# A change to a kernel

A Trainium2 kernel in raw Bass. Each change is traced through the code before it is run; then its result is given, and at the end why.

## The inputs

From the reference program:

~~~python
D_MODEL = 1024
BATCH = 1
SEQ = 256
DEPTH = 1
CHUNK = 64
N_META = 16
Q_BLOCK = 128
HEAD_DIM = 64
ROPE_DIM = HEAD_DIM // 4
ROPE_THETA = 500000.0
SB_HEADS = 8
DSA_HEADS = 8
KV_LATENT = 128
NOPE_DIM = HEAD_DIM - ROPE_DIM
IDX_HEADS = 8
IDX_DIM = 64
TOPK_MAX = 256
N_GROUPS = 4
EXP_PER_GROUP = 8
N_EXPERTS = N_GROUPS * EXP_PER_GROUP
TOP_E = 2
D_EXPERT = 512
EXPERT_BLOCK = 128
NORM_EPS = 1e-6
SB_W = SB_HEADS * HEAD_DIM
DSA_W = DSA_HEADS * HEAD_DIM
SPLITS = (SB_W, SB_W, SB_W, DSA_W, KV_LATENT, ROPE_DIM, IDX_HEADS * IDX_DIM, IDX_DIM, IDX_HEADS, D_MODEL, D_MODEL)
IN_WIDTH = 3 * SB_W + DSA_W + KV_LATENT + ROPE_DIM + IDX_HEADS * IDX_DIM + IDX_DIM + IDX_HEADS + 2 * D_MODEL
DEPTH_2 = 2
PAD = Q_BLOCK - N_META
N_A_LAYERS = DEPTH_2 // 2
N_B_LAYERS = DEPTH_2 - N_A_LAYERS
RMS_EPS = 1e-6
GN_EPS = 1e-5
ROPE_THETA_2 = 10000.0
MASK_VALUE = -1e30
RET_HEADS = 4
RET_QK_DIM = D_MODEL // RET_HEADS
RET_V_DIM = 2 * D_MODEL // RET_HEADS
MLA_HEADS = 8
def setup_inputs(seed=0):
    out = dict(first_inputs(seed))
    for name, value in second_inputs(seed + 1).items():
        if name != "x":
            out[name + "_2"] = value
    return out
def setup_inputs(seed=0):
    import zlib
    import numpy as np
    out = dict(_drawn_inputs(seed))
    spreads = {}
    factors = {'norm_ffn_g': 2.832,
     'b_group': 8.0,
     'b_router': 6.598,
     'norm_mix_g_2': 4.588,
     'norm_ffn_g_2': 4.977,
     'ret_gn_g_2': 8.0,
     'mla_norm_kv_g_2': 8.0,
     'mla_kv_a_norm_g_2': 8.0,
     'mla_q_a_norm_g_2': 8.0,
     'final_g_2': 2.786}
    for name, (base, spread) in spreads.items():
        noise = np.random.default_rng([zlib.crc32(name.encode()), seed]).standard_normal(out[name].shape)
        drawn = base * np.exp(spread * noise) if base else spread * noise
        out[name] = __import__('jax').numpy.asarray(drawn.astype(out[name].dtype))
    for name, factor in factors.items():
        out[name] = (out[name] * factor).astype(out[name].dtype)
    return out
~~~

## The kernel

This version passes the check below. Parts that the changes do not touch are left out, as marked.

~~~python
from contextlib import ExitStack
import numpy as np
import concourse.bass as bass
from concourse import mybir
F32 = mybir.dt.float32
F32R = mybir.dt.float32r
I32 = mybir.dt.int32
ALU = mybir.AluOpType
ACT = mybir.ActivationFunctionType
AX = mybir.AxisListType
P = 128
D = 1024
META = 16
SEQ = 256
T = META + SEQ
CHUNK = 64
KB = D // P
# ... lines 18 to 21 left out
NG, EPG = 4, 8
NE = NG * EPG
# ... lines 24 to 28 left out
ITEMS = NE + OVER
# ... lines 30 to 55 left out
FIRST_SLAB = {}
for _n, (_name, _b) in enumerate(SLABS):
    FIRST_SLAB.setdefault(_name, _n)
N_FIRST = FIRST_SLAB["ret_qk"]
# ... lines 60 to 100 left out
def program(nc, a, out):
# ... lines 102 to 106 left out
    WH = [place(f"wh{i}", [4096], base0 + 49152 + 16384 * i, F32R) for i in range(2)]
    WL = [place(f"wl{i}", [4096], base0 + 81920 + 16384 * i, F32R) for i in range(2)]
    RAWX = place("raw_x", [4096], base0 + 81920 + 16384)
# ... lines 110 to 115 left out
    H, ident, ones, rot, cosw, sinw, gains, rs = fixed.values()
# ... lines 117 to 121 left out
    def wl_of(n):
        return WL[n % 2] if n < N_FIRST else WL[(n + 1) % 2]
    def region(name, shape, off, dt=F32):
        assert R0 + off + 4 * int(np.prod(shape)) <= top, (name, R0 + off + 4 * int(np.prod(shape)) - top)
        return place(name, shape, R0 + off, dt)
    XPT += [region("expert_w6", [4096], 0), place("expert_w7", [4096], base0 + 98304),
            region("expert_w8", [4096], 55680)]
    B = 4 * T
    UH = region("UH", [KB, T], 0, F32R)
    UL = region("UL", [KB, T], 8 * B, F32R)
# ... lines 132 to 175 left out
    PERM = region("PERM", [NT, 2 * WIN], 17280)
# ... lines 177 to 184 left out
    DIAG = region("DIAG", [NT, 4, P], 29056)
# ... lines 186 to 198 left out
    TBL = region("TBL", [ITEMS + 1], ro, I32)
# ... lines 200 to 210 left out
    ST = [region(f"ST{i}", [3, T], 3264 * i) for i in range(2)]
    RO = [region("RO_even", [4, T], 6528), region("RO_odd", [4, T], 17408)]
    RSQ = [region("RSQ_even", [4, T], 10880), region("RSQ_odd", [4, T], 26112)]
    GRS = region("GRS", [T], 15232)
    RHI = region("RHI", [16, T], 59392, F32R)
    RLO = [region(f"RLO{h}", [4, T], 34816 + 6144 * h, F32R) for h in range(RH)]
# ... lines 217 to 227 stand in the diff
    NSQ = region("NSQ", [2, T], 77632)
    NACC = region("NACC", [T], 79808)
    ACC = region("ACC", [T], 80896)
    ACCQ = region("ACCQ", [T], 76544)
    RQS = region("RQS", [T], 82752)
    TH = region("TH", [FB, T], 17408, F32R)
# ... lines 234 to 260 left out
    with ExitStack() as ctx:
        def sem(name):
            return ctx.enter_context(nc.semaphore(name))
        PS = ctx.enter_context(nc.psum_tensor("PS", [P, 8, 512], F32))
        raw_full = [sem(f"raw_full{i}") for i in range(3)]
        lo_first = sem("lo_first")
        hi_done = sem("hi_done")
        lo_done = sem("lo_done")
        unit_done = sem("unit_done")
        freed = {"act": sem("freed_act"), "dve": sem("freed_dve")}
        act_step, dve_step, pool_step = sem("act_step"), sem("dve_step"), sem("pool_step")
        const_in, norm_in, h_in, h_in2, sb_in, bnd_in, dsa_in, moe_in, tab2_in, meta2_in, mla_in = (
            sem(x) for x in ("const_in", "norm_in", "h_in", "h_in2", "sb_in", "bnd_in", "dsa_in", "moe_in", "tab2_in", "meta2_in", "mla_in"))
        dec_in = [sem(f"dec_in{i}") for i in range(3)]
        sq_done, ssq_done, var_done, std_done, nrm_done, nhi_done, nlo_done = (
            sem(x) for x in ("sq_done", "ssq_done", "var_done", "std_done", "nrm_done", "nhi_done", "nlo_done"))
        rot_mm, rot_free, rot_done = sem("rot_mm"), sem("rot_free"), sem("rot_done")
        tt_mm, tt_done = sem("tt_mm"), sem("tt_done")
        gb_sig, sb_neg, sb_z, sb_l, sb_sp, sb_x, sb_e, sb_y, sb_yh, sb_yd = (
            sem(x) for x in ("gb_sig", "sb_neg", "sb_z", "sb_l", "sb_sp", "sb_x", "sb_e", "sb_y", "sb_yh", "sb_yd"))
        ix_mm, ix_relu, ix_used, ix_neg = sem("ix_mm"), sem("ix_relu"), sem("ix_used"), sem("ix_neg")
        kv_mm, kv_done, yb_mm, yb_done = sem("kv_mm"), sem("kv_done"), sem("yb_mm"), sem("yb_done")
        at_l, at_m, at_b, at_e, at_p, at_t, at_ca = (
            sem(x) for x in ("at_l", "at_m", "at_b", "at_e", "at_p", "at_t", "at_ca"))
        z_done, z_hi, z_lo = sem("z_done"), sem("z_hi"), sem("z_lo")
        rt_exp, rt_gd, rt_m = sem("rt_exp"), sem("rt_gd"), sem("rt_m")
        perm_done, tbl_done, ka_zero, diag_done = (
            sem(x) for x in ("perm_done", "tbl_done", "ka_zero", "diag_done"))
        xp_full = [sem(f"xp_full{i}") for i in range(9)]
        xd_done, xw_done, xh_done, xs_done, xt_done, xhid_done, xtr_done, xht_done, xy_done, xye_done, gt_done, xc_done = (
            sem(x) for x in ("xd_done", "xw_done", "xh_done", "xs_done", "xt_done", "xhid_done", "xtr_done",
                             "xht_done", "xy_done", "xye_done", "gt_done", "xc_done"))
        moe_hidden, moe_out, perm_half, dst_done, gt_half, slot_done = (
            sem(x) for x in ("moe_hidden", "moe_out", "perm_half", "dst_done", "gt_half", "slot_done"))
        rank_done, rank_free, rows_done, rows_read, xd_half, xw_half = (
            sem(x) for x in ("rank_done", "rank_free", "rows_done", "rows_read", "xd_half", "xw_half"))
# ... lines 297 to 303 stand in the diff
        rlo_last = sem("rlo_last")
        hi_piece, lo_piece = sem("hi_piece"), sem("lo_piece")
        acc_done, rs_done, col_mm, col_done, msq_done, xm_done, g2_done, h_new, f_gate, gate_t, hg_done, out_done = (
            sem(x) for x in ("acc_done", "rs_done", "col_mm", "col_done", "msq_done", "xm_done", "g2_done",
                             "h_new", "f_gate", "gate_t", "hg_done", "out_done"))
        f_sig, f_hi, f_lo = (sem(x) for x in ("f_sig", "f_hi", "f_lo"))
        stored = sem("stored")
# ... lines 311 to 315 left out
        def sbank(s):
            return PS[:, 4 + s, :]
# ... lines 318 to 324 left out
        def _(sp):
            def load(dst, src, s):
                sp.dma_start(dst, src).then_inc(s, 16)
            def slab(n):
                if n >= 3:
                    sp.wait_ge(lo_done, n - 2)
                if FIRST_SLAB["ret_v"] <= n - 3 < FIRST_SLAB["ret_gate"]:
                    sp.wait_ge(unit_done, UNIT0["rv"] + 3 * (n - 3 - FIRST_SLAB["ret_v"]) + 1)
                name, blocks = SLABS[n]
                load(raw(n)[:, 0:blocks * P], a[name][n - FIRST_SLAB[name]], raw_full[n % 3])
            load(H[:, 0:4, :], a["h_first"][:, 0:4, :], h_in)
            load(ones[:], a["c_ones"], norm_in)
            load(H[:, 4:8, :], a["h_first"][:, 4:8, :], h_in2)
            load(gains[:], a["gains"], norm_in)
            slab(0)
# ... lines 340 to 343 left out
            for n in (1, 2):
                slab(n)
# ... lines 346 to 348 left out
            for n in range(3, 11):
                slab(n)
            sp.wait_ge(rot_done, 10)
            load(BND[:], a["bound"], bnd_in)
            sp.wait_ge(unit_done, SLAB_UNITS[9])
# ... lines 354 to 356 left out
            slab(12)
            sp.wait_ge(sb_yd, PAIRS)
            slab(11)
            sp.wait_ge(yb_mm, 4)
            slab(13)
# ... lines 362 to 364 left out
            sp.wait_ge(unit_done, UNIT0["wo"])
            for name in ("RB", "DESC", "utri", "THR", "IOTA", "WRT", "EBASE", "SLOT"):
                load(small[name][:], a["m_" + name], moe_in)
            sp.wait_ge(lo_done, 12)
            load(XPT[2][:], a["w2"][1], xp_full[2])
            sp.wait_ge(lo_done, 13)
            load(XPT[0][:], a["w13"][1, 0], xp_full[0])
            sp.wait_ge(lo_done, 14)
            load(XPT[1][:], a["w13"][1, 1], xp_full[1])
            sp.wait_ge(unit_done, UNIT0["wo"] + 4)
            load(XPT[3][:], a["w13"][0, 0], xp_full[3])
            load(XPT[5][:], a["w2"][0], xp_full[5])
            sp.wait_ge(unit_done, UNIT0["wo"] + 8)
            load(XPT[4][:], a["w13"][0, 1], xp_full[4])
            sp.wait_ge(nrm_done, 16)
            load(H[:, :, 0:META], a["meta2"], meta2_in)
            load(XPT[6][:], a["w13"][2, 0], xp_full[6])
            load(XPT[7][:], a["w13"][2, 1], xp_full[7])
            sp.wait_ge(ssq_done, 2)
            load(XPT[8][:], a["w2"][2], xp_full[8])
            for e in (3, 4):
                s = e % 2
                sp.wait_ge(xh_done, e - 2)
# ... lines 388 to 393 stand in the diff
                for s in (1, 0):
                    e = sp.value_load(TBL[0:1, bass.ds(i + (2 - s), 1)], min_val=0, max_val=NE - 1)
                    sp.wait_ge(xh_done, i + (1 - s))
                    expert(e, s)
                    sp.wait_ge(xy_done, i + (1 - s))
                    load(XPT[3 * s + 2][:], a["w2"][e], xp_full[3 * s + 2])
            e = sp.value_load(TBL[0:1, bass.ds(items - 1, 1)], min_val=0, max_val=NE - 1)
            sp.wait_ge(xht_done, items)
# ... lines 402 to 415 stand in the diff
            decay(1)
            ahead = FIRST_SLAB["ret_o"] + 2
            for n in range(FIRST_SLAB["ret_gate"] + 1, ahead):
                slab(n)
            sp.wait_ge(gate_t, 16)
            decay(2)
            sp.wait_ge(st_done, 3)
            decay(3)
            for n in range(ahead, FIRST_SLAB["kv_c"]):
                slab(n)
# ... lines 426 to 428 left out
            for n in range(FIRST_SLAB["kv_c"], len(SLABS)):
                slab(n)
            for half in range(2):
                k = slice(4 * half, 4 * half + 4)
                sp.wait_ge(out_done, 4 * (half + 1))
                load(out[:, k, :], OUT[:, k, META:], stored)
            sp.wait_ge(stored, 32)
        @block.tensor
        def _(pe):
# ... lines 438 to 441 left out
            def product(g, n, at_, nk, xh, xl, ready={}, c0=0):
                bank_free(g)
                wh, wl = WH[n % 2], wl_of(n)
                for k in range(nk):
# ... lines 446 to 448 left out
                    for j, (w, x) in enumerate(((wh, xh), (wh, xl), (wl, xh))):
# ... lines 450 to 452 left out
            def slab_ready(n):
                pe.wait_ge(lo_done, n + 1)
            def token_major(g, n, nk, width, col, xh, xl, t0):
                bank_free(g)
                for k in range(nk):
                    c = k * width + col
                    for j, (x, w) in enumerate(((xh, WH[n % 2]), (xl, WH[n % 2]), (xh, wl_of(n)))):
# ... lines 460 to 462 left out
            def token_tail(g, n):
                bank_free(g)
                for k in range(KB):
                    j = k % 4
                    mm = pe.matmul(PS[32 * j:32 * j + 32, g % 4, 0:512], XT[:, k, :], raw(n)[:, 512 * k:512 * k + 512],
# ... lines 468 to 475 left out
            def norm_step(sq, k, nb, c0=0):
                summed[0] += 1
                pe.wait_ge(sq_done, summed[0])
# ... lines 479 to 484 left out
            def products_as_split(g, count, n, nk, xh, xl, parts, c0=0, before=lambda k: None):
                for u in range(count):
                    bank_free(g + u)
                wh, wl = WH[n % 2], wl_of(n)
# ... lines 489 to 500 left out
            def total(count, acc, bank, c0=0):
                pe.wait_ge(acc_done, count)
                pe.matmul(bank[:, c0:T], ones[:], acc[:, c0:], start=True, stop=True).then_inc(ssq_done, 1)
# ... lines 504 to 721 left out
            def routed(k):
# ... lines 723 to 736 left out
                pe.wait_ge(sq_done, summed[0])
# ... lines 738 to 744 left out
            for n in (12, 13):
                if n == 12:
                    slab_ready(n)
                for u in range(4):
                    m = 4 * (n - 12) + u
                    if 4 <= m < 7:
                        pe.wait_ge(lo_piece, 9 + u + 1)
# ... lines 752 to 827 left out
            def hidden(i, s, first=False):
                x, loads = buffers(i, s)
                pe.wait_ge(xht_done, i + (s + 1))
# ... lines 831 to 841 left out
                mm.then_inc(xh_done, 1)
# ... lines 843 to 846 left out
            def outputs(i, s):
                pe.wait_ge(xht_done, i + (s + 3))
                pe.wait_ge(xye_done, i + (s + 2))
# ... lines 850 to 857 left out
            def combine(i, s):
                pe.wait_ge(xye_done, i + (s + 3))
# ... lines 860 to 866 left out
            items = pe.value_load(TBL[0:1, ITEMS:ITEMS + 1], min_val=NE // 2, max_val=ITEMS // 2) * 2
# ... lines 868 to 877 left out
            pe.nop().then_inc(unit_done, 1)
# ... lines 879 to 892 left out
                outputs(i, 0)
                turned(i, 1)
                combine(i, 0)
                outputs(i, 1)
                combine(i, 1)
            expert_pair(2)
# ... lines 899 to 919 stand in the diff
                                           start=(k == 0 and j == 0), stop=(k == KB - 1 and j == 2))
                        if k == KB - 1:
                            mm.then_inc(unit_done, 1)
            def both_norms(k):
                pe.wait_ge(sq_done, 16 + k + 1)
                mm = pe.matmul(sbank(0)[:, META:T], G2[:, k, :], SQ3[:, k, META:], start=(k == 0), stop=(k == KB - 1))
                if k == KB - 1:
                    mm.then_inc(ssq_done, 1)
            pe.wait_ge(g2_done, 2)
# ... lines 929 to 952 stand in the diff
            for h in range(RH):
                slab_ready(n + h)
                if h == 0:
                    pe.wait_ge(xt_done, 1)
                token_tail(UNIT0["rv"] + 3 * h, n + h)
                for j, t0 in enumerate(TOK3[:2]):
                    token_major(UNIT0["rv"] + 3 * h + 1 + j, n + h, KB, 512, 0, *UT, t0)
            n = FIRST_SLAB["ret_gate"]
            def ret_scores(h):
                for j, (c, mk) in enumerate(KEY_COLS):
# ... lines 963 to 966 left out
                    if j == 2:
                        pe.wait_ge(rke_done, h + 1)
# ... lines 969 to 973 left out
            for h in range(4):
                slab_ready(n + h)
                if h == 3:
                    pe.wait_ge(rqk_done, 8)
# ... lines 978 to 981 left out
            def ret_out(k0, k1):
                g, n = UNIT0["rwo"], FIRST_SLAB["ret_o"]
                if k0 == 0:
                    slab_ready(n)
                    for u in range(2):
                        bank_free(g + u)
                for k in range(k0, k1):
# ... lines 989 to 993 left out
                    for u in range(2):
                        c = (16 * u + k) * P
                        for j, (w, x) in enumerate(((WH[n % 2], RHI[:, k, :]), (WH[n % 2], RLO[k // 4][:, k % 4, :]),
                                                    (wl_of(n), RHI[:, k, :]))):
# ... lines 998 to 1199 left out
            pe.wait_ge(acc_done, 49)
            pe.matmul(sbank(0)[:, META:T], ones[:], NACC[:, META:], start=True, stop=False)
            pe.wait_ge(sq_done, 16 + 50)
            pe.matmul(sbank(0)[:, META:T], ones[:], NSQ[:, 1, META:], start=False, stop=True).then_inc(ssq_done, 1)
        @block.scalar
        def _(act):
            steps = [0]
            def link(ins):
                steps[0] += 1
                ins.then_inc(act_step, 1)
                act.wait_ge(act_step, steps[0])
            def hi(n):
                act.wait_ge(raw_full[n % 3], 16 * (n // 3 + 1))
                if n >= 2:
                    act.wait_ge(unit_done, SLAB_UNITS[n - 2])
                w = SLABS[n][1] * P
                act.activation(WH[n % 2][:, 0:w], raw(n)[:, 0:w], ACT.Copy).then_inc(hi_done, 1)
# ... lines 1217 to 1220 left out
            def hi_part(n, q):
                if q == 0:
                    act.wait_ge(raw_full[n % 3], 16 * (n // 3 + 1))
                    act.wait_ge(unit_done, SLAB_UNITS[n - 2])
                w = SLABS[n][1] * P // 4
                c = slice(w * q, w * q + w)
                act.activation(WH[n % 2][:, c], raw(n)[:, c], ACT.Copy)\
                    .then_inc(hi_piece if q < 3 else hi_done, 1)
            def squares(dst, src, nb=1):
                act.activation(dst, src, ACT.Square).then_inc(sq_done, nb)
# ... lines 1231 to 1237 left out
            def scaled(dst, src, gain, k, c0=0):
                c = GAINS[gain] + k
                act.activation(dst, src, ACT.Copy, scale=gains[:, c:c + 1]).then_inc(nhi_done, 1)
            ring = [0]
            def ring_square(src, c0=0):
                j = ring[0]
                ring[0] += 1
                if j >= 2:
                    act.wait_ge(acc_done, 8 + j - 1)
                act.activation(NSQ[:, j % 2, c0:], src, ACT.Square).then_inc(sq_done, 1)
            def high(dst, src, nrm):
                act.wait_ge(nrm_done, nrm)
                act.activation(dst, src, ACT.Copy).then_inc(nhi_done, 1)
# ... lines 1251 to 1286 left out
            act.activation(SBNEG[:], SBM[:], ACT.Copy).then_inc(sb_neg, 1)
            act.activation(IDR[:], ident[:], ACT.Copy).then_inc(sb_neg, 1)
# ... lines 1289 to 1293 left out
            act.activation(WI[:], sbank(2)[:, 0:16].rearrange("p (t h) -> p t h", h=8), ACT.Copy).then_inc(tt_done, 1)
# ... lines 1295 to 1313 left out
            def sb_high(p):
                act.wait_ge(sb_y, p + 1)
                act.activation(YAH[:, p, META:], PS[:, p % 2, META:T], ACT.Copy).then_inc(sb_yh, 1)
            def expanded_keys(p, count):
                act.wait_ge(kv_mm, count)
                act.activation(KH[:, p, :], sbank(p)[:, 0:T], ACT.Copy).then_inc(kv_done, 1)
            def expanded_values(j, count):
                m = DSA_KEYS[j][1]
                act.wait_ge(kv_mm, count)
                act.activation(VH[0:m, j, :], value_bank(j)[0:m, :], ACT.Copy).then_inc(kv_done, 1)
            act.wait_ge(lo_done, 9)
# ... lines 1325 to 1345 left out
            act.wait_ge(lo_done, 11)
# ... lines 1347 to 1365 left out
            for i, (h, t) in enumerate(DSA_STEPS):
# ... lines 1367 to 1376 left out
                act.activation(pt[0:16, (3 + t) * P:(4 + t) * P], b[0:16, 2 * P:3 * P], ACT.Copy).then_inc(at_ca, 1)
# ... lines 1378 to 1381 left out
            for q in range(4):
                hi_part(12, q)
            for m in range(8):
                act.wait_ge(z_done, m + 1)
                act.activation(ZH[:, m, META:], ZT[:, m % 4, META:], ACT.Copy).then_inc(z_hi, 1)
            for q in range(4):
                hi_part(13, q)
            act.activation(small["ROOT"][:], ones[:, 0:1], ACT.Sqrt)
# ... lines 1390 to 1401 left out
            def window():
                act.activation(XW[:], sbank(0)[:, 0:2 * WIN * KB].rearrange("p (k w) -> p k w", k=KB), ACT.Copy)\
                    .then_inc(xw_done, 2)
            act.wait_ge(xd_half, 1)
            act.activation(XW[:, 0:4, :], sbank(0)[:, 0:8 * WIN].rearrange("p (k w) -> p k w", k=4), ACT.Copy)\
                .then_inc(xw_half, 1)
            act.wait_ge(xd_done, 2)
            act.activation(XW[:, 4:8, :], sbank(3)[:, 8 * WIN:16 * WIN].rearrange("p (k w) -> p k w", k=4), ACT.Copy)\
                .then_inc(xw_done, 2)
            act.wait_ge(tbl_done, 1)
            act.nop().then_inc(xye_done, 2)
            act.nop().then_inc(xht_done, 2)
            act.wait_ge(meta2_in, 16)
            act.activation(MSQ[:], H[:, :, 0:META], ACT.Square).then_inc(msq_done, 1)
            def gate(i, s):
                act.wait_ge(xh_done, i + (s + 1))
                act.activation(SG[s][:], PS[:, 5 + s, 0:P], ACT.Sigmoid).then_inc(xs_done, 1)
            def turned(i, s):
                act.wait_ge(xtr_done, i + (s + 1))
                act.activation(HT[s][:], PS[:, 5 + s, 2 * P:3 * P], ACT.Copy).then_inc(xht_done, 1)
            def outputs(i, s):
                act.wait_ge(xy_done, i + (s + 1))
                act.wait_ge(xc_done, i + (s + 1))
                act.activation(YS[s][:], PS[:, 7, 0:2 * P], ACT.Copy).then_inc(xye_done, 1)
            items = act.value_load(TBL[0:1, ITEMS:ITEMS + 1], min_val=NE // 2, max_val=ITEMS // 2) * 2
# ... lines 1427 to 1434 left out
            def expert_pair(i):
                gate(i, 0)
                gate(i, 1)
                act.wait_ge(xd_done, i + 4)
                window()
                turned(i, 0)
                outputs(i, 0)
# ... lines 1442 to 1459 stand in the diff
                hi(n + h + 2)
            act.wait_ge(col_mm, 1)
            act.activation(RCOL[:], sbank(3)[:, 0:4], ACT.Copy).then_inc(col_done, 1)
            act.wait_ge(col_done, 1)
            std(RS1, META)
            for h in range(RH):
# ... lines 1466 to 1468 left out
                hi(n + RH + h + 2)
            for s in range(4):
                for u in range(4):
                    j = 4 * s + u
                    act.wait_ge(freed["dve"], FREED[UNIT0["gate"] + j][1])
                    if j == 0:
                        act.wait_ge(rqk_done, 8)
# ... lines 1476 to 1478 left out
                hi(n + 2 * RH + s + 2)
# ... lines 1480 to 1489 left out
            for h in range(RH):
# ... lines 1491 to 1494 left out
                for v in range(4):
                    act.wait_ge(rn_done, 4 * h + v + 1)
                    act.activation(RHI[:, 4 * h + v, :], RSQ[h % 2][:, v, :], ACT.Copy).then_inc(rhi_done, 1)
            n = FIRST_SLAB["ret_o"]
            for s in range(4):
                for u in range(2):
# ... lines 1501 to 1503 left out
                    scaled(UH[:, m, :], H[:, m, :], "ffn0", m)
                    if s < 3 and u == 0:
                        hi(n + s + 2)
            def ffn(layer, c0=0):
                n = FIRST_SLAB[f"up{layer}"]
                hi(n + 1)
                std(c0=c0)
                f0 = FB * layer
                def high_hidden(p):
                    act.wait_ge(freed["dve"], FREED[UNIT0[f"up{layer}"] + 2 * p + 1][1])
                    act.activation(hidden_tiles(layer, p)[0][:, c0:], FU[p % 2][:, c0:], ACT.Copy).then_inc(f_hi, 1)
# ... lines 1515 to 1552 left out
            act.activation(RCOL[:], sbank(3)[:, 0:4], ACT.Copy).then_inc(col_done, 1)
# ... lines 1554 to 1572 left out
            for i, (h, t) in enumerate(MLA_STEPS):
# ... lines 1574 to 1579 left out
                if t == 0:
                    act.activation(pt[:, 0:P], b[:, 0:P], ACT.Copy)
                    act.activation(pt[0:16, 2 * P:3 * P], b[0:16, P:2 * P], ACT.Copy).then_inc(at_ca, 1)
                else:
                    act.activation(pt[:, 0:4 * P].rearrange("p (j q) -> p j q", j=2)[:, :, P:2 * P],
                                   b[:, 0:2 * P].rearrange("p (j q) -> p j q", j=2), ACT.Copy)
                    act.activation(pt[0:32, 4 * P:5 * P], b[0:32, 2 * P:3 * P], ACT.Copy).then_inc(at_ca, 1)
# ... lines 1587 to 1601 left out
            for s in range(8):
# ... lines 1603 to 1607 left out
                act.activation(HG[:, s, late], H[:, s, late], ACT.Copy, scale=gains[:, c:c + 1]).then_inc(hg_done, 1)
            std(c0=META)
        @block.vector
        def _(dve):
            steps = [0]
            def link(ins):
                steps[0] += 1
                ins.then_inc(dve_step, 1)
                dve.wait_ge(dve_step, steps[0])
            def lo(n):
                dve.wait_ge(hi_done, n + 1)
                w = SLABS[n][1] * P
                dve.tensor_tensor(wl_of(n)[:, 0:w], raw(n)[:, 0:w], WH[n % 2][:, 0:w].bitcast(F32),
                                  ALU.subtract).then_inc(lo_done, 1)
            pieces = [0]
            def lo_part(n, q):
                if q < 3:
                    pieces[0] += 1
                    dve.wait_ge(hi_piece, pieces[0])
                else:
                    dve.wait_ge(hi_done, n + 1)
                w = SLABS[n][1] * P // 4
                c = slice(w * q, w * q + w)
                ins = dve.tensor_tensor(wl_of(n)[:, c], raw(n)[:, c], WH[n % 2][:, c].bitcast(F32), ALU.subtract)
                ins.then_inc(lo_done if q == 3 else lo_piece, 1)
            def freeing(ins, n=1):
                ins.then_inc(freed["dve"], n)
# ... lines 1635 to 1655 left out
            def scale_of_first():
                norms[0] += 1
                dve.wait_ge(ssq_done, norms[0])
                dve.tensor_scalar(rs[:], sbank(0)[:, 0:T], 1.0 / D, EPS, ALU.mult, ALU.add).then_inc(var_done, 1)
# ... lines 1660 to 1664 left out
            dve.wait_ge(hi_done, 1)
            for u in range(4):
                c = slice(1024 * u, 1024 * u + 1024)
                dve.tensor_tensor(WL[0][:, c], RAW[0][:, c], WH[0][:, c].bitcast(F32),
                                  ALU.subtract).then_inc(lo_first if u < 3 else lo_done, 1)
# ... lines 1670 to 1676 left out
            def rotated(j, t, scratch, c0=0):
# ... lines 1678 to 1683 left out
                dve.tensor_tensor(t, t, scratch[j % 2][:, c0:], ALU.add).then_inc(rot_done, 1)
# ... lines 1685 to 1690 left out
            def sb_softplus(p):
                dve.wait_ge(sb_l, p + 1)
                dve.scalar_tensor_tensor(out=SB_L[p % 2][:], in0=PS[:, 4 + 2 * (p % 2):6 + 2 * (p % 2), 0:SBW], scalar=0.0,
                                         in1=SB_L[p % 2][:], op0=ALU.max, op1=ALU.add).then_inc(sb_sp, 1)
            def index_scores(j0, n):
                for j in range(j0, j0 + n):
# ... lines 1697 to 1700 left out
                    if h:
                        dve.wait_ge(ix_used, j)
                        dve.scalar_tensor_tensor(out=sc, in0=RL[j % 4][:, 0:nk], scalar=WI[:, t, h:h + 1], in1=sc,
                                                 op0=ALU.mult, op1=ALU.add).then_inc(ix_used, 1)
# ... lines 1705 to 1715 left out
            def key_mask(t):
# ... lines 1717 to 1720 left out
                dve.tensor_scalar(NEG[:, t, 0:nk], sc, -1.0, BIG, ALU.add, ALU.mult).then_inc(ix_neg, 1)
            def sb_out(p):
                dve.wait_ge(sb_yh, p + 1)
                dve.tensor_tensor(YAL[:, p, META:], PS[:, p % 2, META:T], YAH[:, p, META:].bitcast(F32),
                                  ALU.subtract).then_inc(sb_yd, 1)
# ... lines 1726 to 1766 left out
            def dsa_maxima(i):
# ... lines 1768 to 1773 left out
                dve.tensor_tensor_reduce(PR[i % 4][:, 0:nk], sbank(i % 4)[:, 0:nk], NEG[:, t, 0:nk], 1.0,
                                         -3.4e38, ALU.add, ALU.max, mx).then_inc(at_m, 1)
# ... lines 1776 to 1799 left out
            for m in range(8):
# ... lines 1801 to 1808 left out
                dve.tensor_tensor(ZT[:, m % 4, META:], ZT[:, m % 4, META:], GA[:, m, META:], ALU.add).then_inc(z_done, 1)
# ... lines 1810 to 1822 left out
            LG, RSC = q["LG"], q["RSC"]
            norms[0] += 1
            dve.wait_ge(ssq_done, norms[0])
            dve.tensor_scalar(RSC[:], sbank(1)[:, 72:72 + NT], 1.0 / D, EPS, ALU.mult, ALU.add).then_inc(var_done, 1)
# ... lines 1827 to 1830 left out
            for t in range(NT):
                ins = dve.scalar_tensor_tensor(out=LG[:, t, :], in0=sbank(1)[:, 36 * t:36 * t + 36], scalar=RSC[:, t:t + 1],
# ... lines 1833 to 1847 left out
            for t in range(NT):
                ins = dve.tensor_tensor(q["EM"][:, t, :].rearrange("p (g e) -> p g e", g=NG),
# ... lines 1850 to 1856 left out
            dve.tensor_tensor(q["MM"][:], q["O1"][:], q["O2"][:], ALU.add).then_inc(rt_m, 1)
            dve.tensor_tensor(q["M2"][:], q["M2"][:], q["M1"][:], ALU.subtract).then_inc(rt_exp, 1)
            CC, TA, TF, IO = q["CC"], q["TA"], q["TF"], q["IOTA"]
            DST, GATES, EBASE, CODE = q["DST"], q["GATES"], q["EBASE"], q["CODE"]
# ... lines 1861 to 1876 left out
            dve.tensor_tensor(CODE[:], CODE[:], rank, ALU.add).then_inc(rank_free, 1)
# ... lines 1878 to 1881 left out
            def window(pair):
# ... lines 1883 to 1885 left out
                for t in range(NT):
                    dve.wait_ge(perm_half, pair + (t + 1))
                    ins = dve.scalar_tensor_tensor(out=PERM[:, t, :], in0=IO[:], scalar=DST[:, 1, t:t + 1],
                                                   in1=PERM[:, t, :], op0=ALU.is_equal, op1=ALU.add)
                ins.then_inc(perm_done, 2)
            window(0)
            dve.wait_ge(rt_gd, 3)
            link(dve.tensor_reduce(q["PG"][:], q["GE"][:], AX.X, ALU.add))
            link(dve.scalar_tensor_tensor(out=GATES[:, 0, :], in0=q["M2"][:], scalar=1.0, in1=q["PG"][:],
                                          op0=ALU.add, op1=ALU.mult))
            link(dve.reciprocal(GATES[:, 0, :], GATES[:, 0, :]))
            link(dve.tensor_tensor(GATES[:, 1, :], GATES[:, 0, :], q["M2"][:], ALU.mult))
            for t in range(NT):
                for c, tile in enumerate((DST, GATES)):
                    for o in range(2):
                        ins = dve.tensor_scalar(DIAG[:, t, 2 * c + o, :], ident[:], tile[:, o, t:t + 1], None, ALU.mult)
                ins.then_inc(diag_done, 1)
            dve.wait_ge(diag_done, NT)
            dve.wait_ge(perm_done, 2)
            dve.tensor_scalar(DST[:], DST[:], -2.0 * WIN, None, ALU.add).then_inc(dst_done, 2)
# ... lines 1906 to 1910 left out
            link(dve.tensor_reduce(TF[0:1, ITEMS:ITEMS + 1], TA[0:1, 0:OVER // 2], AX.X, ALU.add))
            link(dve.tensor_scalar(TF[0:1, ITEMS:ITEMS + 1], TF[0:1, ITEMS:ITEMS + 1], float(NE // 2), None, ALU.add))
            dve.tensor_copy(TBL[0:1, :], TF[0:1, :]).then_inc(tbl_done, 1)
            dve.wait_ge(tbl_done, 1)
            dve.nop().then_inc(xc_done, 2)
            dve.nop().then_inc(slot_done, 1)
            def weights(i, s):
# ... lines 1918 to 1924 left out
                dve.tensor_scalar(q["SLOT"][:], q["SLOT"][:], float(WIN), None, ALU.add).then_inc(slot_done, 1)
                dve.tensor_tensor(GT[s][:], GT[s][:], GT2[s][:], ALU.add).then_inc(gt_done, 1)
# ... lines 1927 to 1931 left out
            items = dve.value_load(TBL[0:1, ITEMS:ITEMS + 1], min_val=NE // 2, max_val=ITEMS // 2) * 2
            def next_window(i):
# ... lines 1934 to 1937 left out
                dve.tensor_scalar(DST[:], DST[:], -2.0 * WIN, None, ALU.add).then_inc(dst_done, 2)
# ... lines 1939 to 1946 left out
            weights(0, 0)
            weights(0, 1)
            def expert_pair(i):
                next_window(i)
                weights(i, 0)
                weights(i, 1)
# ... lines 1953 to 1982 stand in the diff
            dve.tensor_scalar(rs[:, META:], sbank(0)[:, META:T], 1.0 / D, EPS * EPS, ALU.mult, ALU.add)\
                .then_inc(var_done, 1)
            root(rs)
# ... lines 1986 to 1992 stand in the diff
                    g = UNIT0["rqk"] + 4 * h + 2 * p
                    b = g % 4
                    dve.wait_ge(unit_done, g + 2)
                    pair = PS[:, b:b + 2, 0:T]
                    dst_ = (RQ, RK)[p]
                    link(dve.tensor_tensor(R1[:], pair, bc(cosw[:].unsqueeze(1), [P, 2, T]), ALU.mult))
                    freeing(dve.tensor_tensor(R2[:], pair, bc(sinw[:].unsqueeze(1), [P, 2, T]), ALU.mult), 2)
                    dve.wait_ge(freed["dve"], FREED[g + 1][1])
                    dve.tensor_tensor(dst_[:, 2 * h, :], R1[:, 0, :], R2[:, 1, :], ALU.subtract)
# ... lines 2002 to 2007 stand in the diff
                c = GAINS["final"] + k
                dve.scalar_tensor_tensor(out=H[:, k, META:], in0=H[:, k, META:], scalar=gains[:, c:c + 1],
                                         in1=RS1[:, META:], op0=ALU.mult, op1=ALU.mult).then_inc(nrm_done, 1)
            for h in range(RH):
                lo(n + RH + h + 2)
                for u, j in enumerate((2, 0, 1)):
                    dve.wait_ge(freed["act"], FREED[UNIT0["rv"] + 3 * h + u][1])
                    dve.tensor_scalar(RVV[h][:, j, :], RVV[h][:, j, :], float(RV), VSUM[:, 3 * h + j:3 * h + j + 1],
                                      ALU.mult, ALU.subtract).then_inc(vc_done, 1)
# ... lines 2017 to 2021 left out
            for s in range(4):
                for u in range(4):
# ... lines 2024 to 2026 left out
                    freeing(dve.tensor_tensor(GATE[:, j, :], gbank(g)[:, 0:T], rs[:], ALU.mult))
                    if j:
                        silu(j - 1)
                if s < 3:
                    lo(n + 2 * RH + s + 2)
# ... lines 2032 to 2047 left out
            lo(n + 2 * RH + 5)
            for h in range(RH):
# ... lines 2050 to 2053 left out
                dve.tensor_tensor(rsq[:, 0:2, :], rsq[:, 0:2, :], rsq[:, 2:4, :], ALU.add).then_inc(rsum_done, 1)
# ... lines 2055 to 2058 left out
                dve.tensor_scalar(GRS[:], sbank(3)[:, 0:T], 1.0 / RV, GN_EPS * RV * RV, ALU.mult, ALU.add).then_inc(gvar, 1)
# ... lines 2060 to 2064 left out
            for v in range(4):
                k = 4 * (RH - 1) + v
                dve.wait_ge(rhi_done, k + 1)
                dve.tensor_tensor(RLO[RH - 1][:, v, :], RSQ[(RH - 1) % 2][:, v, :], RHI[:, k, :].bitcast(F32), ALU.subtract)\
                    .then_inc(rlo_last, 1)
            n = FIRST_SLAB["ret_o"]
            for s in range(4):
                for u in range(2):
                    m = 2 * s + u
                    add_to_h(UNIT0["rwo"] + m, m)
                    if m:
                        dve.wait_ge(nhi_done, 16 + m)
                        remainder(UL[:, m - 1, :], H[:, m - 1, :], UH[:, m - 1, :], "ffn0", m - 1).then_inc(nlo_done, 1)
# ... lines 2078 to 2080 left out
            remainder(UL[:, 7, :], H[:, 7, :], UH[:, 7, :], "ffn0", 7).then_inc(nlo_done, 1)
# ... lines 2082 to 2099 left out
            def scaled_sum(layer, s, c0=0):
# ... lines 2101 to 2104 left out
                dve.tensor_tensor(H[:, s, c0:], FT[s % 2][:, c0:], H[:, s, c0:], ALU.add).then_inc(h_new, 1)
            ffn(0)
            n = FIRST_SLAB["down0"]
            for s in range(8):
                scaled_sum(0, s)
                if s:
                    dve.wait_ge(nhi_done, 24 + s)
                    remainder(UL[:, s - 1, :], H[:, s - 1, :], UH[:, s - 1, :], "kv", s - 1).then_inc(nlo_done, 1)
# ... lines 2113 to 2115 left out
            remainder(UL[:, 7, :], H[:, 7, :], UH[:, 7, :], "kv", 7).then_inc(nlo_done, 1)
# ... lines 2117 to 2163 left out
            def mla_maxima(i):
# ... lines 2165 to 2170 left out
                dve.tensor_tensor_reduce(PR2[i % 2][:, 0:nk], sbank(i % 2)[:, 0:nk], NEG2[:, 144 * t:144 * t + nk], 1.0,
                                         -3.4e38, ALU.add, ALU.max, mx).then_inc(at_m, 1)
# ... lines 2173 to 2176 left out
            for i, (h, t) in enumerate(MLA_STEPS):
# ... lines 2178 to 2186 left out
                if i == 0:
                    lo_part(FIRST_SLAB["kv_b"], 1)
                for name, q in MLA_PIECES.get(i - 1, ()):
                    lo_part(FIRST_SLAB[name], q)
# ... lines 2191 to 2194 left out
            lo_part(n + 1, 3)
            for s in range(2):
# ... lines 2197 to 2203 left out
                if s == 0:
                    lo(n + 2)
# ... lines 2206 to 2209 left out
            for s in range(8):
                scaled_sum(1, s, META)
                if n + s + 2 < len(SLABS):
                    lo(n + s + 2)
# ... lines 2214 to 2218 left out
        def _(pool):
            low_count = [0]
            def lows(dst, hi_, src, nb, c0=0):
                for k in range(nb):
                    low_count[0] += 1
                    pool.wait_ge(nhi_done, low_count[0])
                    pool.tensor_tensor(dst[:, k, c0:], src[:, k, c0:], hi_[:, k, c0:].bitcast(F32), ALU.subtract)\
                        .then_inc(nlo_done, 1)
            pool.memset(KA[:, :, T:], 0.0).then_inc(ka_zero, 1)
            lows(UL, UH, SQ, KB)
            for m in range(8):
                pool.wait_ge(z_hi, m + 1)
                pool.tensor_tensor(ZL[:, m, META:], ZT[:, m % 4, META:], ZH[:, m, META:].bitcast(F32), ALU.subtract)\
                    .then_inc(z_lo, 1)
            for k in range(1, KB - 1):
                pool.wait_ge(sq_done, 8 + k + 1)
                if k > 1:
                    pool.wait_ge(sq_first, k - 1)
                pool.tensor_tensor(UMA[:, META:], (UMA[:] if k > 1 else UMT[:, 0, :])[:, META:], UMT[:, k, META:],
                                   ALU.add).then_inc(sq_first, 1)
            pool.wait_ge(tbl_done, 1)
            for k in range(KB):
                c = GAINS["final"] + k
                ins = pool.tensor_scalar(G2[:, k, :], ones[:], gains[:, c:c + 1], gains[:, c:c + 1], ALU.mult, ALU.mult)
            ins.then_inc(g2_done, 1)
            pool.wait_ge(g2_done, 1)
            pool.tensor_scalar(G2[:], G2[:], EPS, None, ALU.add).then_inc(g2_done, 1)
            pool.wait_ge(meta2_in, 16)
            c, c2 = GAINS["final"], GAINS["mix0"]
# ... lines 2248 to 2253 stand in the diff
                    taken[0] += 1
                    pool.wait_ge(sq_done, 16 + taken[0])
                    if m == 0 and first is None:
                        continue
                    if m > 1 or (m == 1 and first is not None):
                        pool.wait_ge(acc_done, taken[0] - 1)
                    left = (src(0) if m == 1 else dst[:]) if first is None else (first if m == 0 else dst[:])
                    pool.tensor_tensor(dst[:, c0:], left[:, c0:], src(m)[:, c0:], ALU.add)\
# ... lines 2262 to 2268 stand in the diff
            accumulate(NACC1, lambda m: SQ3[:, m, :], 8, None, META)
            for h in range(RH):
                if h < 2:
                    pool.wait_ge(rqk_done, 8)
                else:
                    pool.wait_ge(st_mm, 3 * (h - 1))
                pool.tensor_copy(RKE[h % 2][:].rearrange("p b (j c) -> p b j c", j=4),
                                 RK[:, 2 * h:2 * h + 2, 240:272].unsqueeze(2).broadcast_to([P, 2, 4, 32]))\
                    .then_inc(rke_done, 1)
            for k in range(4 * (RH - 1)):
                h, v = k // 4, k % 4
                pool.wait_ge(rhi_done, k + 1)
                pool.tensor_tensor(RLO[h][:, v, :], RSQ[h % 2][:, v, :], RHI[:, k, :].bitcast(F32), ALU.subtract)\
                    .then_inc(rlo_done, 1)
            def ffn(layer, c0=0):
                for p in range(FB):
                    pool.wait_ge(f_hi, FB * layer + p + 1)
                    th, tl = hidden_tiles(layer, p)
                    pool.tensor_tensor(tl[:, c0:], FU[p % 2][:, c0:], th[:, c0:].bitcast(F32), ALU.subtract)\
# ... lines 2288 to 2292 left out
            pool.wait_ge(acc_done, 24)
            pool.tensor_scalar(ACC[:], NACC[:], EPS * 4 * P / D, None, ALU.mult).then_inc(msq_done, 1)
            pool.tensor_scalar(ACCQ[:], NACC[:], EPS * 6 * P / D, None, ALU.mult).then_inc(msq_done, 1)
            pool.wait_ge(msq_done, 3)
# ... lines 2297 to 2303 left out
def constants():
# ... lines 2305 to 2309 left out
    c["c_ones"] = np.ones((P, P), f4)
    i, j = np.indices((P, P))
    c["c_negu"] = np.where(i >= j, -1.0, 0.0).astype(f4)
    c["c_negones"] = -np.ones((P, P), f4)
    c["m_utri"] = (i < j).astype(f4)
    def swap(period, half):
        r = np.zeros((P, P), f4)
        for m in range(P):
# ... lines 2318 to 2320 left out
            elif w < 2 * half:
# ... lines 2322 to 2441 left out
~~~

## The check

Each version is built for the chip and then run in the instruction-level simulator with its race detector on. The run must end, and the outputs must be finite and agree with the reference within bounds. A version can fail by a data race, a semaphore race, a deadlock, NaN or inf, wrong values, a read of memory that it has not written, or a refusal by the build. The simulator fills memory that was never written with NaN and refuses most reads of bytes that still belong to an earlier tile. The race detector takes semaphore waits and drains, with what follows from them, as order. Queue order serves between TensorE's matmuls and transposes, except in the row-tile case below; on another engine it does not order a compute instruction's write after an earlier compute instruction's read, whatever the distance. It also counts as data races, when nothing orders them, two engines on one PSUM bank and 32-partition quadrant, reads included; two matmuls from different row tiles of one tiling mode into one bank and quadrant; and two Pool instructions in which different Q7 cores both read or both write the same 16 partitions, the cores being counted from each operand's start partition. A wait on an engine's compute instruction covers its earlier compute instructions. Most reads of SBUF or PSUM bytes last written under another tensor's name are refused, padding included.

## Change 1, to the kernel above

~~~diff
--- before.py
+++ after.py
@@ -217,11 +217,12 @@
     G2 = region("G2", [KB, P], 43392)
     RS1 = region("RS1", [T], 47488)
     NACC1 = region("NACC1", [T], 48576)
-    SQ3 = region("SQ3", [KB, T], 64384)
+    SQ3 = region("SQ3", [KB, T], 17408)
+    WHX = region("WHX", [4096], 55680, F32R)
     MSQ = region("MSQ", [KB, META], 74144)
     XM = region("XM", [KB, META], 74656)
     GFG = region("GFG", [KB], 74112)
-    XT = region("XT", [KB, 32], 59392)
+    XT = region("XT", [KB, 32], 72064)
     RCOL = region("RCOL", [4], 83872)
     VSUM = region("VSUM", [12], 83904)
     RKE = [place(f"RKE{i}", [2, P], base0 + 114688 + 4 * (KB * T + 3 * P + T * i)) for i in range(2)]
@@ -297,7 +298,8 @@
         sq_first = sem("sq_first")
         xt_done = sem("tail_done")
         gsig_done = sem("gsig_done")
-        rqk_done, rke_done = sem("rqk_done"), sem("rke_done")
+        rqk_done, rke_done, meta_hi, ms_step = (
+            sem(x) for x in ("rqk_done", "rke_done", "meta_hi", "ms_step"))
         st_mm, st_done, vc_done, gr_done, rsum_done, rsq_done, gv_mm, gvar, gstd, rn_done, rhi_done, rlo_done = (
             sem(x) for x in ("st_mm", "st_done", "vc_done", "gr_done", "rsum_done", "rsq_done", "gv_mm",
                              "gvar", "gstd", "rn_done", "rhi_done", "rlo_done"))
@@ -388,6 +390,8 @@
                 expert(e, s)
                 sp.wait_ge(xy_done, e - 2)
                 load(XPT[3 * s + 2][:], a["w2"][e], xp_full[3 * s + 2])
+            sp.wait_ge(xh_done, 3)
+            slab(N_FIRST)
             sp.wait_ge(tbl_done, 1)
             items = sp.value_load(TBL[0:1, ITEMS:ITEMS + 1], min_val=NE // 2, max_val=ITEMS // 2) * 2
             with sp.Fori(4, items - 2, 2) as i:
@@ -402,14 +406,15 @@
             expert(e, 1)
             sp.wait_ge(xye_done, items)
             load(XPT[5][:], a["w2"][e], xp_full[5])
-            slab(N_FIRST)
             load(rot[:], a["rot_mla"], tab2_in)
             load(cosw[:], a["cos_ret"], tab2_in)
             load(sinw[:], a["sin_ret"], tab2_in)
+            sp.wait_ge(xht_done, items + 1)
+            slab(N_FIRST + 1)
             sp.wait_ge(moe_hidden, 1)
             def decay(h):
                 load(DEC[h % 3][:], a["decay"][h], dec_in[h % 3])
-            for n in range(N_FIRST + 1, FIRST_SLAB["ret_gate"] + 1):
+            for n in range(N_FIRST + 2, FIRST_SLAB["ret_gate"] + 1):
                 slab(n)
             sp.wait_ge(rqk_done, 8)
             decay(0)
@@ -899,21 +904,16 @@
             with pe.Fori(4, items, 2) as i:
                 expert_pair(i)
             pe.nop().then_inc(moe_hidden, 1)
-            pe.wait_ge(msq_done, 1)
-            pe.wait_ge(sq_done, 17)
-            for k in range(KB):
-                pe.matmul(sbank(1)[:, 0:META], ones[:], MSQ[:, k, :], start=(k == 0), stop=(k == KB - 1))
+            pe.wait_ge(xm_done, 3)
+            pe.wait_ge(xye_done, items + 2)
+            pe.matmul(sbank(1)[:, 0:META], ones[:], MSQ[:, 0, :], start=True, stop=True)
+            slab_ready(N_FIRST)
             def first_units(us, ks):
-                wh, wl = WH[N_FIRST % 2], wl_of(N_FIRST)
+                wh, wl = WHX, wl_of(N_FIRST)
                 for k in ks:
                     pe.wait_ge(nhi_done, 8 + k + 1)
                     pe.wait_ge(nlo_done, 8 + k + 1)
                     for u in us:
-                        if k == 0:
-                            if u < 3:
-                                pe.wait_ge(lo_piece, 12 + u + 1)
-                            else:
-                                slab_ready(N_FIRST)
                         c = (u * KB + k) * P
                         for j, (w, x) in enumerate(((wh, UH), (wh, UL), (wl, UH))):
                             mm = pe.matmul(gbank(UNIT0["rqk"] + u)[:, 0:T], w[:, c:c + P], x[:, k, :],
@@ -929,24 +929,21 @@
             n = N_FIRST
             for u in range(4):
                 bank_free(UNIT0["rqk"] + u)
-            both_norms(0)
-            first_units((0, 1), range(0, 1))
-            both_norms(1)
-            first_units((0, 1), range(1, 2))
-            both_norms(2)
-            first_units((0, 1), range(2, 3))
-            both_norms(3)
-            first_units((0, 1), range(3, 4))
-            both_norms(4)
-            first_units((2, 3), range(0, 4))
-            for k in range(5, KB):
+            for k in range(KB):
+                first_units((0, 1), range(k, k + 1))
                 both_norms(k)
-            first_units(range(4), range(4, KB))
-            total(8, NACC1, sbank(2), META)
+            first_units((2, 3), range(KB))
             for h in range(1, RH):
-                slab_ready(n + h)
+                if h > 1:
+                    slab_ready(n + h)
                 for u in range(4):
+                    if h == 1 and u < 3:
+                        pe.wait_ge(lo_piece, 12 + u + 1)
+                    elif h == 1:
+                        slab_ready(n + h)
                     product(UNIT0["rqk"] + 4 * h + u, n + h, 8 * u, KB, *U)
+                    if h == 1 and u == 0:
+                        total(8, NACC1, sbank(2), META)
                 if h == 1:
                     scale_columns(1)
             n = FIRST_SLAB["ret_v"]
@@ -1442,18 +1439,18 @@
                 turned(i, 1)
                 outputs(i, 1)
             expert_pair(2)
+            act.wait_ge(xm_done, 2)
+            act.activation(UH[:, :, 0:META], XM[:], ACT.Copy).then_inc(meta_hi, 1)
+            act.wait_ge(raw_full[N_FIRST % 3], 16 * (N_FIRST // 3 + 1))
+            act.activation(WHX[:], RAWX[:], ACT.Copy).then_inc(hi_done, 1)
             with act.Fori(4, items, 2) as i:
                 expert_pair(i)
-            hi_part(N_FIRST, 0)
-            act.wait_ge(xm_done, 2)
-            act.activation(UH[:, :, 0:META], XM[:], ACT.Copy)
             for m in range(KB):
                 act.wait_ge(moe_out, m + 1)
                 act.activation(UH[:, m, META:], H[:, m, META:], ACT.Copy, scale=GFG[:, m:m + 1]).then_inc(nhi_done, 1)
                 act.activation(SQ3[:, m, META:], H[:, m, META:], ACT.Square).then_inc(sq_done, 1)
-                if m in (0, 2, 3):
-                    hi_part(N_FIRST, 1 + max(0, m - 1))
-            hi(N_FIRST + 1)
+            for q in range(4):
+                hi_part(N_FIRST + 1, q)
             std()
             n = FIRST_SLAB["ret_qk"]
             for h in range(RH):
@@ -1953,30 +1950,34 @@
                 gated(i, 0)
                 gated(i, 1)
             expert_pair(2)
+            dve.wait_ge(meta_hi, 1)
+            dve.tensor_tensor(UL[:, :, 0:META], XM[:], UH[:, :, 0:META].bitcast(F32), ALU.subtract)
+            dve.wait_ge(hi_done, N_FIRST + 1)
+            dve.tensor_tensor(wl_of(N_FIRST)[:], RAWX[:], WHX[:].bitcast(F32), ALU.subtract).then_inc(lo_done, 1)
             with dve.Fori(4, items, 2) as i:
                 expert_pair(i)
             dve.wait_ge(xc_done, items + 2)
             def split_of_sum(m):
                 dve.wait_ge(nhi_done, 8 + m + 1)
-                if m == 0:
-                    dve.tensor_tensor(UL[:, :, 0:META], XM[:], UH[:, :, 0:META].bitcast(F32), ALU.subtract)
                 dve.scalar_tensor_tensor(out=UL[:, m, META:], in0=H[:, m, META:], scalar=GFG[:, m:m + 1],
                                          in1=UH[:, m, META:].bitcast(F32), op0=ALU.mult, op1=ALU.subtract)\
                     .then_inc(nlo_done, 1)
-            for m in range(8):
+            def add_experts(m):
                 dve.tensor_tensor(H[:, m, META:], gbank(m // 2)[:, SEQ * (m % 2):SEQ * (m % 2) + SEQ],
                                   H[:, m, META:], ALU.add).then_inc(moe_out, 1)
+            for m in range(4):
+                add_experts(m)
+            dve.wait_ge(moe_out, 4)
+            freeing(dve.nop(), 3)
+            split_of_sum(0)
+            for m in range(4, 8):
+                add_experts(m)
+                split_of_sum(m - 3)
             dve.wait_ge(moe_out, 8)
-            freeing(dve.nop(), 5)
-            lo_part(N_FIRST, 0)
-            split_of_sum(0)
-            lo_part(N_FIRST, 1)
-            for m in range(1, 4):
+            freeing(dve.nop(), 2)
+            for m in range(5, 8):
                 split_of_sum(m)
-            lo_part(N_FIRST, 2)
-            lo_part(N_FIRST, 3)
-            for m in range(4, 8):
-                split_of_sum(m)
+            lo_part(N_FIRST + 1, 0)
             norms[0] += 1
             dve.wait_ge(ssq_done, norms[0])
             dve.tensor_scalar(rs[:, 0:META], sbank(1)[:, 0:META], 1.0 / D, EPS, ALU.mult, ALU.add)
@@ -1986,7 +1987,7 @@
             dve.wait_ge(tab2_in, 48)
             dve.tensor_tensor(cosw[:], cosw[:], rs[:], ALU.mult)
             link(dve.tensor_tensor(sinw[:], sinw[:], rs[:], ALU.mult))
-            lo(N_FIRST + 1)
+            dve.wait_ge(acc_done, 8)
             n = FIRST_SLAB["ret_qk"]
             for h in range(RH):
                 for p in range(2):
@@ -2002,6 +2003,9 @@
                     dve.tensor_tensor(dst_[:, 2 * h + 1, :], R2[:, 0, :], R1[:, 1, :], ALU.add)\
                         .then_inc(rqk_done, 1)
                     dve.wait_ge(rqk_done, 2 * h + p + 1)
+                    if h == 0 and p == 0:
+                        for q in range(1, 4):
+                            lo_part(n + 1, q)
                 lo(n + h + 2)
             scale_of(D, RS1, 2, EPS, META)
             for k in range(KB):
@@ -2248,6 +2252,13 @@
             pool.tensor_tensor(GFG[:], gains[:, c:c + KB], gains[:, c2:c2 + KB], ALU.mult).then_inc(xm_done, 1)
             pool.tensor_tensor(XM[:], H[:, :, 0:META], gains[:, c2:c2 + KB].unsqueeze(2).broadcast_to([P, KB, META]),
                                ALU.mult).then_inc(xm_done, 1)
+            pool.wait_ge(msq_done, 1)
+            for k in range(1, KB):
+                ins = pool.tensor_tensor(MSQ[:, 0, :], MSQ[:, 0, :], MSQ[:, k, :], ALU.add)
+                if k < KB - 1:
+                    ins.then_inc(ms_step, 1)
+                    pool.wait_ge(ms_step, k)
+            ins.then_inc(xm_done, 1)
             taken = [0]
             def accumulate(dst, src, nb, first=None, c0=0):
                 for m in range(nb):
@@ -2262,7 +2273,7 @@
                         .then_inc(acc_done, 2 if m == 1 and first is None else 1)
             def ring(m):
                 return NSQ[:, m % 2, :]
-            pool.wait_ge(xm_done, 2)
+            pool.wait_ge(xm_done, 3)
             pool.wait_ge(moe_out, 8)
             pool.tensor_tensor(XT[:], H[:, :, 240:272], GFG[:].unsqueeze(2).broadcast_to([P, KB, 32]), ALU.mult)\
                 .then_inc(xt_done, 1)
~~~

### Trace

1. The diff in order.
- Regions: SQ3 moves from 64384 to 17408 (8704 bytes, ending at 26112). New WHX sits at 55680..72064. XT moves to 72064..73088.
- Semaphores: `meta_hi` and `ms_step` are new.
- sp: `slab(N_FIRST)` is issued before the expert loop, after `xh_done` 3. `slab(N_FIRST + 1)` is issued after `xht_done` items+1.
- PE: one MSQ matmul; first_units reads WHX; units (0,1) come first with both_norms between, then (2,3); `total` moves; `lo_piece` 13..15 now serve slab N_FIRST+1.
- ACT: UH meta columns and WHX are written before the loop; hi_part now serves N_FIRST+1.
- DVE: UL meta columns and the low part come before the loop; adds and splits are interleaved; freeing is 3 then 2; an `acc_done` wait is added.
- Pool: MSQ is summed in place, and `xm_done` reaches 3.

2. Slab numbers. Slabs 12 and 13 feed the unit "wo", so N_FIRST = 14 fits. WH is at base0+49152 and +65536, and WL at +81920 and +98304. RAWX is at +98304, the bytes of WL[1] and of XPT[7]. The prefetch waits (`lo_done` 12, 13, 14, then `wo`+4, `wo`+8) place XPT[0..2] on RAW[0..2], XPT[3] and XPT[4] on WH, and XPT[5] on WL[0]. wl_of(14) = WL[15 % 2] = WL[1].

3. Could the early load of slab 14 overwrite live expert weights? XPT[7] holds `a["w13"][2, 1]`, read only by the hidden product of item 2. `mm.then_inc(xh_done, 1)` gives 3 after items 0, 1 and 2. The load waits for 3, and no later load targets XPT[7]. The wait inside slab, `lo_done` 12, is already met. Closed.

4. WHX has exactly XPT[8]'s bytes, which hold w2 of item 2. ACT writes WHX after expert_pair(2), whose `outputs(i, 0)` waits `xy_done` 3. Item 2's output product has then completed, and XPT[8] is loaded only once. Closed by that wait.

5. Could ACT hang on `raw_full[2]` reaching 80? sp needs `xy_done` 2 and `xh_done` 3, both from PE work on items 0..2. ACT has already served items 2 and 3, so sp and ACT do not depend on each other in a circle. DVE then waits `meta_hi` and `hi_done` 15, set by ACT without DVE's loop.

6. Low part: DVE writes WL[1] while reading RAWX at the same bytes, element onto element, in one instruction. ACT's read of RAWX precedes `hi_done` 15. The fp32 tensor_tensor has no 2-port mode by the Trainium skill's VectorE page, so no half of the tile runs ahead. PE reads WL[1] under its own name after `slab_ready(14)`.

7. Meta columns. UH spans 0..8704 and UL 8704..17408. XPT[6] covers 0..16384 and is dead after `xh_done` 3, which ACT's gate(2,0) waits. The highest meta write is UL[7, 0:16], at 16320..16384, inside that dead range. XM is ready by `xm_done` 2. DVE's UL meta write precedes split_of_sum(0), whose `nlo_done` covers it.

8. MSQ. Pool waits `msq_done` 1. For k = 1 it adds, increments `ms_step` to 1 and waits 1. At k = 4 it waits 4, at k = 6 it waits 6, and k = 7 increments `xm_done` to 3. Each in-place write is ordered after the one before. PE waits 3. Bank 5 was last read by the ACT gate and turned steps; `xye_done` items+2 (2 initial plus items) covers both. DVE's gated step precedes the transposes behind those.

9. slab 15 into RAW[0], the bytes of XPT[0]: the last user is the hidden product of item items-2. `xht_done` starts at 2, so items+1 means items 0..items-2 have been turned. The read is over. The last item's weights are already requested, so no hang.

10. slab 17 used to be held by `lo_done` 15 after the loop, and that count is now early. Could it overwrite XPT[2], w2 of item items-2? It still follows `moe_hidden`. That is a nop, but PE's `combine(i, 1)` waits `xye_done` i+4 = items+2 before it, so every output product has completed. Closed by that wait. slab 16 has the same cover.

11. WH[1] for slab 15 lies on XPT[4]; ACT writes it after its loop, which waited the last `xy_done`. WL[0] lies on XPT[5]; DVE has passed `xc_done` items+2. hi_piece and lo_piece keep their counts: three pieces for slab 15 instead of slab 14. PE u = 0 needs 13, which DVE gives before its norm wait. Counts 14 and 15 and `lo_done` 16 come within h = 0, p = 0, after units 0 and 1, already computed. No cycle.

12. Freed counts. The total remains 5. After m = 0..3, banks 0 and 1 are drained and `moe_out` 4 is waited before the nop gives 3. PE still calls bank_free for all four units before first_units. Whether an earlier count could admit the wrong bank therefore does not matter: the last threshold needs the count after `moe_out` 8, if FREED is cumulative over these five. FREED's table is left out.

13. Splits. DVE calls run 0, then 1..4 paired with adds 4..7, then 5..7, each once. Each waits `nhi_done` 9+m, and ACT produced that after `moe_out` m+1, which orders the H write before DVE's read. ACT needs nothing from PE here.

14. SQ3 over PERM (17280 onward) and any expert tile up to 26112: ACT writes SQ3 after `moe_out`, which follows `xc_done` items+2, so expert work is finished. RQ's place is left out, but if it shares 17408, DVE's write follows `acc_done` 8 (Pool reads) and the both_norms `ssq_done` wait (PE reads). XT lies within SQ3's old range. R1 and R2 are left out; an overlap with WHX, still read for units 2 and 3, cannot be shown.

15. PE order: both_norms accumulates in bank 4, the units in banks of their own, and `total` in bank 6, so no open group is cleared. `ssq_done` still comes as norms then total. hi(16) waits SLAB_UNITS[14], and lo(16) over WL[1] follows `hi_done` 17, so reuse is covered.

16. Weighing: no fault follows from the printed lines. The riskiest new access is slab 17's load over XPT[2], now released early by `lo_done`; PE's `xye_done` wait before the `moe_hidden` nop closes it. Unprinted placements leave some doubt. The forecast is a pass.

Verdict before the run: it passes the check (chance of passing: 79 in 100).

### Result

The version passed the check. It also gave the right result on a Trainium2 chip.

## Why change 1 passed

A near version failed with a data race:

~~~text
RaceCondition: Single-core race (core 0)
WRITE(RQ_185) without proper synchronization with prior op READ(SQ3_214) which is Pool instruction #48, but this WRITE is only synchronized with Pool instructions through #46.
Prior Instruction I-12727 :  PL TensorTensor out=[dt.float32@NACC1_213_set+16:[[272, 128], [1, 256]]] in=[dt.float32@SQ3_214_set+16:[[2176, 128], [1, 256]], dt.float32@SQ3_214_set+288:[[2176, 128], [1, 256]]] op=AluOpType.add  update:S[acc_done]+=2
[cut]
~~~

From that version to this one:

~~~diff
--- before.py
+++ after.py
@@ -1988,4 +1988,5 @@
             dve.tensor_tensor(cosw[:], cosw[:], rs[:], ALU.mult)
             link(dve.tensor_tensor(sinw[:], sinw[:], rs[:], ALU.mult))
+            dve.wait_ge(acc_done, 8)
             n = FIRST_SLAB["ret_qk"]
             for h in range(RH):
~~~

The change moves `SQ3` to offset 17408. The near version's message reports that DVE's write of `RQ` is unordered with Pool's earlier read of `SQ3`, so the two share bytes; `RQ`'s own placement is not printed.

The Pool read is the first add of `accumulate(NACC1, lambda m: SQ3[:, m, :], 8, None, META)`. Its two inputs start 272 elements apart and it updates `acc_done` by 2, which is the m = 1 step. DVE was synchronized with Pool only through #46, and the read is #48.

The `ssq_done` wait before the `RQ` loop does not help. It follows PE's `both_norms` reads of `SQ3`, and PE waits there on `sq_done`, not on Pool's sum. PE's own wait for `acc_done` 8 sits in `total`, which now comes after the first product of h = 1, so it does not guard the first `RQ` write.

The only difference between the versions is `dve.wait_ge(acc_done, 8)` before `for h in range(RH):`. The m = 1 add gives 2 and the adds m = 2 to 7 give one each, so 8 means that all eight blocks have been read. The deciding rule is the check's: a write needs semaphore order after another engine's read of the same bytes. The message names the pair, and the code supplies the wait.

The trace in hindsight. Step 14 decided it: it tied DVE's `RQ` write to `acc_done` 8 for Pool's reads and to `ssq_done` for PE's. It held the overlap only as "if it shares 17408", since that placement is left out; the near version's message settles that the tiles overlap. Step 16 ranked the slab 17 load as the riskiest access, while the near version failed at the `RQ` write.

Step 12 left FREED's thresholds open and step 14 left `R1` and `R2` against `WHX` open. The pass shows that neither gives a fault in the simulator, and the chip run gave the right result.

When a tile moves onto bytes that a later stage writes, list every engine that reads it and check that the new writer's waits and drains, with what follows from them, cover each reader; here PE's finished sum said nothing about Pool's reads.
